# A change to a kernel

A Trainium2 kernel in raw Bass. Each change is traced through the code before it is run; then its result is given, and at the end why.

## The inputs

From the reference program:

~~~python
D_MODEL = 2048
BATCH = 1
SEQ = 512
DEPTH = 1
HEAD_DIM = 128
GDN_HEADS = 8
GDN_WIDTH = GDN_HEADS * HEAD_DIM
GDN_CONV = 4
GDN_CHUNK = 64
MOBA_HEADS = 8
MOBA_WIDTH = MOBA_HEADS * HEAD_DIM
MOBA_BLOCK = 256
MOBA_TOPK = 3
MOBA_QCHUNK = 32
ROPE_THETA = 10000.0
EPS = 1e-6
N_BRANCH = 2
SPLIT_SIZES = [3 * GDN_WIDTH, GDN_WIDTH, GDN_HEADS, GDN_HEADS,
               3 * MOBA_WIDTH, MOBA_WIDTH, N_BRANCH * D_MODEL]
SPLIT_POINTS = [int(s) for s in np.cumsum(SPLIT_SIZES)[:-1]]
IN_COLS = int(sum(SPLIT_SIZES))
kernel_name = "hybrid_gdn_moba_gated_merge"
_drawn_inputs = setup_inputs
def setup_inputs(seed: int = 0) -> dict:
    key = jax.random.key(seed)
    ks = jax.random.split(key, 14)
    f32 = jnp.float32
    x = jax.random.normal(ks[0], (BATCH, SEQ, D_MODEL), f32)
    norm_w = 1.0 + 0.02 * jax.random.normal(ks[1], (DEPTH, D_MODEL), f32)
    w_in = jax.random.normal(ks[2], (DEPTH, D_MODEL, IN_COLS), f32) * D_MODEL ** -0.5
    gdn_conv_w = jax.random.normal(ks[3], (DEPTH, GDN_CONV, 3 * GDN_WIDTH), f32) * GDN_CONV ** -0.5
    gdn_a_log = jnp.log(jax.random.uniform(ks[4], (DEPTH, GDN_HEADS), f32, 1.0, 16.0))
    dt = jnp.exp(jax.random.uniform(ks[5], (DEPTH, GDN_HEADS), f32, np.log(1e-3), np.log(1e-1)))
    gdn_dt_bias = dt + jnp.log(-jnp.expm1(-dt))
    gdn_norm_w = 1.0 + 0.02 * jax.random.normal(ks[6], (DEPTH, HEAD_DIM), f32)
    moba_q_norm_w = 1.0 + 0.02 * jax.random.normal(ks[7], (DEPTH, HEAD_DIM), f32)
    moba_k_norm_w = 1.0 + 0.02 * jax.random.normal(ks[8], (DEPTH, HEAD_DIM), f32)
    w_out_gdn = jax.random.normal(ks[9], (DEPTH, GDN_WIDTH, D_MODEL), f32) * GDN_WIDTH ** -0.5
    w_out_moba = jax.random.normal(ks[10], (DEPTH, MOBA_WIDTH, D_MODEL), f32) * MOBA_WIDTH ** -0.5
    w_o = jax.random.normal(ks[11], (DEPTH, D_MODEL, D_MODEL), f32) * D_MODEL ** -0.5
    return {"x": x, "norm_w": norm_w, "w_in": w_in, "gdn_conv_w": gdn_conv_w,
            "gdn_a_log": gdn_a_log, "gdn_dt_bias": gdn_dt_bias, "gdn_norm_w": gdn_norm_w,
            "moba_q_norm_w": moba_q_norm_w, "moba_k_norm_w": moba_k_norm_w,
            "w_out_gdn": w_out_gdn, "w_out_moba": w_out_moba, "w_o": w_o}
def setup_inputs(seed=0):
    import zlib
    import numpy as np
    out = dict(_drawn_inputs(seed))
    spreads = {}
    factors = {'norm_w': 5.157, 'gdn_norm_w': 8.0, 'moba_q_norm_w': 8.0, 'moba_k_norm_w': 8.0}
    for name, (base, spread) in spreads.items():
        noise = np.random.default_rng([zlib.crc32(name.encode()), seed]).standard_normal(out[name].shape)
        drawn = base * np.exp(spread * noise) if base else spread * noise
        out[name] = __import__('jax').numpy.asarray(drawn.astype(out[name].dtype))
    for name, factor in factors.items():
        out[name] = (out[name] * factor).astype(out[name].dtype)
    return out
~~~

## The kernel

This version passes the check below. Parts that the changes do not touch are left out, as marked.

~~~python
from contextlib import ExitStack
import numpy as np
import concourse.bass as bass
from concourse import mybir
F32 = mybir.dt.float32
F32R = mybir.dt.float32r
ALU = mybir.AluOpType
ACT = mybir.ActivationFunctionType
AX_X = mybir.AxisListType.X
P = 128
D = 2048
T = 512
NT = T // P
KT = D // P
H = 8
# ... lines 16 to 22 left out
COL_GATE = COL_MOBA + 4 * W
# ... lines 24 to 28 left out
NW = len(STRIPES)
N1 = NW * H
BA_G = 11
X_SPLIT = 3 * D // 4
HALF = T // 2
COLS = 512
UK = 2
UNIT = UK * COLS
RINGS = 4
SLOT_A, SLOT_B, SLOT_C = range(3)
NP = 7
P11, P12, PS1, PS2, PS4, PS3, P22 = range(NP)
# ... lines 41 to 43 left out
G_QUADS, Y_QUADS, W_QUADS = 4, 4, 2
Y0, YB, W0 = G_QUADS, G_QUADS + 2, G_QUADS + Y_QUADS
NQ = W0 + W_QUADS
BLOCK_E, BLOCK_ROW, BLOCK_COL = (0, 2, 1, 0), (0, 0, 1, 1), (0, 1, 1, 0)
BLOCK_PRODUCT = (P12, PS4, PS3, P22)
LEAD = RINGS
def ku(q):
    return 2 if Y0 <= q < W0 else 4
def unit(q, p=0, j=0):
    return sum(NP * ku(i) for i in range(q)) + p * ku(q) + j
def ended(q, p):
    return unit(q, p, ku(q) - 1) + 1
def formed(q, i, j):
    return sum(4 * ku(b) for b in range(q)) + i * ku(q) + j + 1
def op_loads(q, j, slot, nth):
    quads = sum(j < ku(b) for b in range(q))
    before = (1, N1 // RING, 1)[slot]
    return 16 * (before + (2, 1, 3)[slot] * quads + nth + 1)
def place(n):
    for q in range(NQ):
        if n < unit(q + 1):
            p, j = divmod(n - unit(q), ku(q))
            return q, p, j
# ... lines 67 to 76 stand in the diff
         unit(3, P22, 0): (OF_A, PS2), unit(4, P11, 0): (OF_A, PS4), unit(4, P11, 1): (OF_A, PS3),
         unit(4, P12, 1): (OF_A, P22),
         unit(4, PS4, 0): (OF_B, P11), unit(4, PS4, 1): (OF_B, P12), unit(4, PS3, 0): (OF_B, PS1),
# ... lines 80 to 87 left out
SEMS = """
# ... lines 89 to 97 left out
 vT_mm vb ks_mm vbk vn_mm vn st_mm st o_mm o_sq o_hi o_lo o_ss o_ln o_rn o_1 o_2 o_out
 zclamp zsig zs
 b_sq b_hi b_lo b_ss b_ln b_rn b_n b_cos b_sinlo b_sinhi b_rope bvT_mm bvT
# ... lines 101 to 107 stand in the diff
    xs = x[0]
    outs = out[0]
    w_in3 = w_in[0].rearrange("(k p) c -> p k c", p=P)
    wg3 = w_out_gdn[0].rearrange("(k p) c -> p k c", p=P)
    wm3 = w_out_moba[0].rearrange("(k p) c -> p k c", p=P)
# ... lines 113 to 118 stand in the diff
        def sb(name, shape, dt=F32, at=ctx):
            return at.enter_context(nc.sbuf_tensor(name, shape, dt))
# ... lines 121 to 130 left out
        h_hi32, h_hi = sb_both("h_hi", [P, KT, T], ctx)
        h_lo32, h_lo = sb_both("h_lo", [P, KT, T], ctx)
        late = ExitStack()
        ops = sb("operands", [P, 3, 4, UNIT], at=late)
# ... lines 135 to 137 left out
        late = ExitStack()
        E = [sb(f"e_block{i}", [P, 2, COLS], at=late) for i in range(3)]
        late.close()
        sg = sb("sg", [P, 2, 2, T])
# ... lines 142 to 144 left out
        lnscale = sb("lnscale", [P, 1])
        ones_f = sb("ones_f", [P, P])
# ... lines 147 to 152 stand in the diff
        ba = mgt[:, 0, :6 * NT * H].rearrange("p (b t h) -> p b t h", b=6, t=NT)
        alog, dtb = mgt[:, 1, 0:H], mgt[:, 1, H:2 * H]
        ssx, rsx = mgt[:, 1, 2 * H:2 * H + NT], mgt[:, 1, 2 * H + NT:2 * H + 2 * NT]
        late = ExitStack()
        ring_hi = sb("ring_hi", [P, RINGS, UNIT], F32R, at=late)
        ring_lo = sb("ring_lo", [P, RINGS, UNIT], F32R, at=late)
        S32, S = sb_both("sums", [P, 3, 2, 8, HALF], late)
# ... lines 160 to 227 left out
        def sums(i, which):
            return S[:, i, (which, 1 - which, which)[i]]
        def sums32(i):
            return S32[:, i, (1, 0, 1)[i]]
        def region(arr, kh, th):
            return arr[:, 8 * kh:8 * kh + 8, th * HALF:(th + 1) * HALF]
        hi, lo, sm = (h_hi, h_hi32), (h_lo, h_lo32), (S, S32)
        regions = (((hi, 0, 0), (lo, 0, 0), (hi, 1, 0), (lo, 1, 0), (hi, 0, 1), (lo, 0, 1), (lo, 1, 1)),
                   ((sm, 0, 0), (sm, 0, 1), (sm, 1, 0), (sm, 1, 1), (hi, 1, 1), (hi, 1, 0), (hi, 0, 1)))
        def branch_part(b, p, which, f32=False):
            both, i, j = regions[b][p]
            arr = both[1 if f32 else 0]
            full = arr[:, i, j] if both is sm else region(arr, i, j)
            return full[:, 4 * which:4 * which + 4, :]
        def stage(b):
# ... lines 243 to 253 stand in the diff
            kh, th = {P11: (0, 0), P12: (1, 0), PS3: (0, 1), P22: (1, 1)}[p]
            return region(h_hi, kh, th)[:, k, tok], region(h_lo, kh, th)[:, k, tok]
        def right(q, kb, cb, j):
            k = kb * UK * ku(q) + UK * j
            if q < Y0:
                src, c = w_in3, COL_GATE + 2 * COLS * q
            elif q < W0:
                src, c = (wg3, wm3)[(q - Y0) // 2], 2 * COLS * (q % 2)
            else:
                src, c = wo3, 2 * COLS * (q - W0)
# ... lines 264 to 273 left out
        op_loaded = ((s["x_loaded0"], s["x_loaded1"], s["x_loaded2"], s["x_loaded3"]),
# ... lines 275 to 278 left out
        x_res = (s["x_res0"], s["x_res1"], s["x_res2"])
# ... lines 280 to 283 left out
        def _(sp):
# ... lines 285 to 366 left out
            def load_gate(q, i):
# ... lines 368 to 375 left out
                if q >= YB:
# ... lines 377 to 379 left out
                    sp.dma_start(part_tile(b), m_dram[q - YB, i]).then_inc(gate_loaded[b % 2], 16)
            def load_x(q, i):
# ... lines 382 to 388 left out
                sp.dma_start(E[e][:], token_block(xs, q, i)).then_inc(x_res[e], 16)
            def quad_loads(q):
# ... lines 391 to 397 left out
                if q == Y0 - 1:
                    sp.wait_ge(s["pe_unit"], ended(q, PS1))
                    sp.wait_ge(s["o_out"], 16 * H)
                    sp.dma_start(stage(0), o_dram[0:H].rearrange("k p t -> p k t")).then_inc(s["stage_a"], 16)
# ... lines 402 to 412 left out
                if q == Y0 - 1:
                    sp.wait_ge(s["pe_unit"], ended(q, PS4))
                    sp.wait_ge(s["ob_out"], 16 * H)
                    sp.dma_start(stage(1), o_dram[H:].rearrange("k p t -> p k t")).then_inc(s["stage_b"], 16)
                if Y0 <= q < W0:
                    load_gate(q, 3)
                if q + 1 < NQ:
# ... lines 420 to 428 stand in the diff
        def _(pool):
# ... lines 430 to 442 left out
            def head(h, p):
# ... lines 444 to 449 stand in the diff
                        .then_inc(s["ob_out"], 16)
                pool.wait_ge(s["Ln"], h + 1)
# ... lines 452 to 457 stand in the diff
                    pool.wait_ge(s["s_mm"], 4 * h)
# ... lines 459 to 492 stand in the diff
                    pool.wait_ge(s["g_sig"], 3 * (4 * q + i) + 3)
                    pool.dma_start(g_dram[q, i], flat(E[e])).then_inc(e_stored[e], 16)
                elif q < YB:
                    pool.wait_ge(s["y_g"], 4 * (q - Y0) + i + 1)
                    pool.dma_start(m_dram[q - Y0, i], flat(E[e])).then_inc(e_stored[e], 16)
# ... lines 498 to 537 stand in the diff
        def _(pe):
            def products(slot, k0, k1):
# ... lines 540 to 547 left out
                if k1 == KT:
                    mm.then_inc(s["win_done"], 1)
            def products_half(slot, half):
                tok = slice(half * T // 2, (half + 1) * T // 2)
# ... lines 552 to 629 left out
            def ma(h, k):
                src = (xb, xa, xb)[k]
# ... lines 632 to 717 left out
            def head(h, p):
# ... lines 719 to 816 left out
            def beta_alpha(half):
                tok = slice(half * T // 2, (half + 1) * T // 2)
# ... lines 819 to 863 left out
            last = H - 1
# ... lines 865 to 895 left out
            def product_unit(q, p, j):
# ... lines 897 to 902 left out
                for t in range(2):
# ... lines 904 to 906 left out
                    for kk in range(UK):
                        k = UK * j + kk
                        c = slice(kk * COLS, (kk + 1) * COLS)
                        a_hi, a_lo = left(q, p, k, t)
# ... lines 911 to 953 left out
        def _(act):
# ... lines 955 to 1077 left out
            def head(h, p):
# ... lines 1079 to 1144 left out
            last = H - 1
# ... lines 1146 to 1196 left out
            def op_hi(n):
# ... lines 1198 to 1200 left out
                else:
                    act.wait_ge(s["pe_unit"], n - LEAD + 1)
                if p in (P11, P12, PS4):
                    act.wait_ge(op_loaded[SOURCE[p]][j], op_loads(q, j, SOURCE[p], (P11, P12, PS4).index(p) // 2))
                else:
                    act.wait_ge(s["t_formed"], formed(q, (PS1, PS2, PS3, P22).index(p), j))
                act.activation(ring_hi[:, n % RINGS, :], ops[:, SOURCE[p], j, :], ACT.Copy).then_inc(s["op_hi"], 1)
            head(last, last - 1)
            def copy_out(q, p):
                e = {P11: 0, PS1: 1, PS2: 2, PS3: 0}[p]
                act.wait_ge(s["pe_unit"], ended(q, p))
                if p == PS3:
                    if q < YB:
                        act.wait_ge(e_stored[0], stored(q, 0))
                    else:
                        act.wait_ge(s["yT_mm"], 4 * (q - YB) + 1)
                elif q > 0:
# ... lines 1218 to 1220 left out
                    else:
                        act.wait_ge(s["yT_mm"], 4 * (q - 1 - YB) + i + 1)
                for t in range(2):
                    act.activation(E[e][:, t, :], bank[2 * PAIR[p] + t][:], ACT.Copy).then_inc(s["e_copy"], 1)
# ... lines 1225 to 1228 left out
            def merged_copy(q, i):
                b = 4 * (q - YB) + i
                act.wait_ge(s["yT_mm"], b + 1)
                k = 8 * (q - YB) + 4 * BLOCK_COL[i]
                tok = slice(BLOCK_ROW[i] * HALF, (BLOCK_ROW[i] + 1) * HALF)
                for d in range(2):
# ... lines 1235 to 1280 stand in the diff
                else:
                    act.wait_ge(s["a_step"], STEP_AT[phase, p])
                    src = branch_part(b, p, 1, True)
                act.wait_ge(s["pe_unit"], PART_FREE[b][p])
                act.activation(branch_part(b, p, 0), src, ACT.Copy).then_inc(s["a_hi"], 1)
# ... lines 1286 to 1288 left out
            op_hi(2)
            zsig(last, 1)
            op_hi(3)
# ... lines 1292 to 1298 stand in the diff
            pTc(last, 1)
            op_hi(6)
# ... lines 1301 to 1306 stand in the diff
                            unit(W0, PS1, 2): PS2, unit(W0, PS2, 1): PS4, unit(W0, PS2, 3): PS3,
                            unit(W0, PS4, 1): P22}
            for n in range(8, N_UNITS):
                op_hi(n)
                for q in range(W0):
# ... lines 1312 to 1314 left out
                    for i in range(4):
                        if q < Y0 and n == ended(q, BLOCK_PRODUCT[i]) + LEAD + 1:
                            gate_sigmoid(q, i)
# ... lines 1318 to 1328 stand in the diff
                    merged_hi(merged_hi_at[n])
        @block.vector
        def _(dve):
# ... lines 1332 to 1338 left out
            def cgrow(h):
                dve.wait_ge(s["cgrow_mm"], h + 1)
                dve.wait_ge(s["cg_dts"], h)
                for t in range(NT):
                    dve.scalar_tensor_tensor(dT[:, tile4(t)], G2[:, tile4(t)], hcol[:, HC_CG, t:t + 1],
                                             plane(C_DMASK), ALU.subtract, ALU.add).then_inc(s["cg_arg"], 1)
# ... lines 1345 to 1363 left out
            def sq_lo(h, c):
                k = ("gk", "gq")[c]
                dve.wait_ge(s["sq_hi"], 2 * h + c + 1)
                dve.tensor_tensor(rawc_r[k][:, 4:], rawc[k][:, 4:], onorm_r[:].bitcast(F32), ALU.subtract).then_inc(s["sq_lo"], 1)
# ... lines 1368 to 1467 left out
            def b_norm(h, c):
                r, w = ((kr, R_KW), (qr, R_QW))[c]
                x_ = pt[:, c, :]
                lo, hi = slice(0, P // 2), slice(P // 2, P)
# ... lines 1472 to 1483 left out
                dve.tensor_tensor(r[:], r[:], pt[:, 3, :], ALU.add).then_inc(s["b_rope"], 1)
            def bvTs(h):
                dve.wait_ge(s["bvT_mm"], h + 1)
                dve.wait_ge(s["pv_mm"], h)
                dve.tensor_copy(vT[:], A2[:]).then_inc(s["bvT"], 1)
            def softmax_max(h, t):
                ps = (A0, A1)[t % 2]
                dve.wait_ge(s["s_mm"], 4 * h + t + 1)
# ... lines 1492 to 1504 left out
            def attn_out(h):
                dve.wait_ge(s["pv_mm"], h + 1)
                dve.wait_ge(s["zs"], 2 * h + 2)
                dve.tensor_tensor(pr1[:], A0[:], zB[:], ALU.mult).then_inc(s["ob"], 1)
            def head(h, p):
                n = h * NW
                if p is None:
# ... lines 1512 to 1519 left out
                    sq_lo(h, 0)
# ... lines 1521 to 1526 stand in the diff
                    zclamp(p, 1)
                    softmax_max(p, 1)
                    softmax_norm(p, 0)
# ... lines 1530 to 1535 stand in the diff
                    conv(h, 0)
                    split(n + 2, 2)
# ... lines 1538 to 1543 stand in the diff
                kT(h)
                silu(h, 1)
# ... lines 1546 to 1551 stand in the diff
                split(n + 4, 0)
# ... lines 1553 to 1560 stand in the diff
                ma(h, 0)
# ... lines 1562 to 1569 stand in the diff
                b_lo(h, 0)
# ... lines 1571 to 1587 left out
            last = H - 1
# ... lines 1589 to 1605 left out
            dve.tensor_tensor(w16s[:, :, 1, :], w16[:], w16s[:, :, 0, :].bitcast(F32), ALU.subtract).then_inc(s["w16_lo"], 1)
# ... lines 1607 to 1614 left out
            def decays():
# ... lines 1616 to 1620 left out
                dve.tensor_tensor(ab, ab, parts[:, :, 1, :], ALU.add).then_inc(s["hc_set"], 1)
# ... lines 1622 to 1631 left out
            def cumulated():
# ... lines 1633 to 1638 left out
                dve.tensor_tensor(ba[:, 3], ba[:, 2], ba[:, 1], ALU.subtract).then_inc(s["ba_step"], 1)
            def head_columns():
# ... lines 1641 to 1643 left out
                for kind, b in ((HC_G, 5), (HC_CG, 1), (HC_B, 0), (HC_KD, 3), (HC_GL, 2)):
                    dve.tensor_copy(hc[:, :, kind, :], ba[:, b].rearrange("p t h -> p h t")).then_inc(s["hc_set"], 1)
                for kind, b in ((HC_NB, 0), (HC_NBE, 4)):
# ... lines 1647 to 1652 stand in the diff
            def op_lo(n):
                q, p, j = place(n)
                dve.wait_ge(s["op_hi"], n + 1)
# ... lines 1656 to 1659 left out
                dve.tensor_tensor(ring_lo[:, n % RINGS, :], ops[:, SOURCE[p], j, :],
                                  ring_hi[:, n % RINGS, :].bitcast(F32), ALU.subtract).then_inc(s["op_lo"], 1)
            head(last, last - 1)
# ... lines 1663 to 1669 stand in the diff
            def block_add(q, i):
                e, p = BLOCK_E[i], BLOCK_PRODUCT[i]
                dve.wait_ge(s["pe_unit"], ended(q, p))
# ... lines 1673 to 1680 left out
                elif q < W0:
                    b = 4 * (q - Y0) + i
                    dve.wait_ge(gate_loaded[b % 2], 16 * (b // 2 + 1 + max(0, b // 2 - 3)))
                    dve.tensor_tensor(flat(E[e]), flat(E[e]), gate_tile(b), ALU.mult).then_inc(s["y_g"], 1)
# ... lines 1685 to 1726 stand in the diff
                if p == PS1:
                    a_step(n, dst, st21, st22, ALU.add)
                elif p == PS2:
# ... lines 1730 to 1734 left out
            def branch_lo(phase, p):
                b = phase - OF_A
                if p in (P11, P12, P22):
                    src = stage_part(b, *{P11: (0, 0), P12: (1, 0), P22: (1, 1)}[p])
                else:
# ... lines 1740 to 1785 stand in the diff
            op_lo(5)
            softmax_max(last, 3)
# ... lines 1788 to 1797 stand in the diff
                               unit(4, PS2, 0): (OF_B, PS1), unit(4, PS2, 1): (OF_B, PS2),
                               unit(4, PS4, 0): (OF_B, PS4), unit(5, PS4, 1): (OF_B, PS3)}
            branch_lo_at = {unit(3, PS3, 2): (OF_A, P11), unit(3, PS3, 3): (OF_A, P12), unit(3, P22, 0): (OF_A, PS1),
# ... lines 1801 to 1805 left out
            for n in range(8, N_UNITS):
                q, p, j = place(n)
                op_lo(n)
                for qb in range(NQ):
                    for pb in range(NP):
                        if n == ended(qb, pb) + LEAD - 1:
                            if qb >= W0 and pb in (P11, PS1, PS2, PS3):
# ... lines 1813 to 1829 stand in the diff
                    branch_lo(*branch_lo_at[n])
                if n == unit(W0 - 1, PS1, 0):
                    merged_lo(P11)
# ... lines 1833 to 1853 stand in the diff
                    merged_lo(PS3)
                elif n == unit(W0, PS4, 2):
# ... lines 1856 to 1886 left out
        args.append(nc.dram_tensor(name, a.shape, mybir.dt.from_np(a.dtype), kind="ExternalInput").ap())
# ... lines 1888 to 1891 left out
~~~

## The check

Each version is built for the chip and then run in the instruction-level simulator with its race detector on. The run must end, and the outputs must be finite and agree with the reference within bounds. A version can fail by a data race, a semaphore race, a deadlock, NaN or inf, wrong values, a read of memory that it has not written, or a refusal by the build. The simulator fills memory that was never written with NaN and refuses most reads of bytes that still belong to an earlier tile.

## Change 1, to the kernel above

~~~diff
--- before.py
+++ after.py
@@ -67,10 +67,9 @@
     return NQ, 0, n - unit(NQ)
 N_UNITS = unit(NQ)
 OWN, OF_A, OF_B, OF_MERGED = range(4)
-STEP_AT = {(OWN, PS1): 3, (OWN, PS2): 5, (OWN, PS4): 7,
-           (OF_A, PS1): 8, (OF_A, PS2): 9, (OF_A, PS4): 10, (OF_A, PS3): 11,
-           (OF_B, PS1): 12, (OF_B, PS2): 13, (OF_B, PS4): 14, (OF_B, PS3): 15,
-           (OF_MERGED, PS1): 17, (OF_MERGED, PS2): 19, (OF_MERGED, PS4): 21}
+STEP_AT = {(OF_A, PS1): 11, (OF_A, PS2): 12, (OF_A, PS4): 13, (OF_A, PS3): 14,
+           (OF_B, PS1): 15, (OF_B, PS2): 16, (OF_B, PS4): 17, (OF_B, PS3): 18,
+           (OF_MERGED, PS1): 20, (OF_MERGED, PS3): 21, (OF_MERGED, PS2): 22, (OF_MERGED, PS4): 23}
 PART_FREE = ((ended(3, P11), ended(3, P11), ended(3, P12), ended(3, P12), ended(3, PS3), ended(3, PS3), ended(3, P22)),
              (ended(3, PS1), ended(3, PS1), ended(3, PS2), ended(3, PS2), ended(3, P22), ended(5, PS1), ended(5, PS4)))
 HI_AT = {unit(3, PS3, 0): (OF_A, P11), unit(3, PS3, 1): (OF_A, P12), unit(3, PS3, 2): (OF_A, PS1),
@@ -101,7 +100,7 @@
  s_mm s_mask s_max s_nmax s_exp s_rec s_norm pT_mm pT pv_mm ob ob_out
  t_formed op_hi op_lo pe_unit e_copy c_add g_clamp g_sig y_g y_sum yT_mm mg_copy
  gate_loaded0 gate_loaded1 x_res0 x_res1 x_res2
- e_stored0 e_stored1 e_stored2 stage_a stage_b a_step a3_step a_hi a_lo
+ e_stored0 e_stored1 e_stored2 stage_a stage_b a_step own_stored a_hi a_lo
 """.split()
 def hybrid_layer(nc, x, norm_w, w_in, gdn_conv_w, gdn_a_log, gdn_dt_bias, gdn_norm_w, moba_q_norm_w,
                  moba_k_norm_w, w_out_gdn, w_out_moba, w_o, consts, rope, out):
@@ -113,6 +112,7 @@
     wo3 = w_o[0].rearrange("(k p) c -> p k c", p=P)
     o_dram = nc.dram_tensor("branch_outputs", (2 * H, P, T), F32, kind="Internal").ap()
     g_dram = nc.dram_tensor("gates", (G_QUADS, 4, P, 2 * COLS), F32, kind="Internal").ap()
+    own_dram = nc.dram_tensor("row_sums", (4, P, 8, HALF), F32, kind="Internal").ap()
     m_dram = nc.dram_tensor("branch_a", (2, 4, P, 2 * COLS), F32, kind="Internal").ap()
     ctx = ExitStack()
     with ctx:
@@ -147,6 +147,7 @@
         ones = sb("ones", [P, P], F32R)
         mean = sb("mean", [P, P], F32R)
         chan = sb("chan", [P, P])
+        own = sg[:].rearrange("p a b t -> p (a b t)").rearrange("p (k t) -> p k t", t=HALF)
         zB, zt = mgt[:, 0, :], mgt[:, 1, :]
         baT = sg[:4 * H, 0, 0, :]
         ab = mgt[:, 1, P:P + NT * 2 * H].rearrange("p (t c) -> p t c", t=NT)
@@ -243,11 +244,23 @@
             return S32[:, 2 * b].rearrange("p h k t -> p (h k t)").rearrange("p (k t) -> p k t", t=T)
         def stage_part(b, kh, th):
             return stage(b)[:, 4 * kh:4 * kh + 4, th * HALF:(th + 1) * HALF]
+        def merged_hi_plane(p):
+            return {P11: region(h_hi, 0, 0), P12: region(h_hi, 1, 0), PS1: S[:, 0, 0], PS2: S[:, 1, 0], PS4: S[:, 1, 1],
+                    PS3: region(h_hi, 0, 1), P22: region(h_hi, 1, 1)}[p]
+        def merged_lo_plane(p):
+            return {P11: S[:, 2, 0], P12: S[:, 2, 1], PS1: S[:, 0, 1], PS2: region(h_lo, 0, 0), PS4: region(h_lo, 1, 0),
+                    PS3: region(h_lo, 0, 1), P22: region(h_lo, 1, 1)}[p]
+        def merged_f32(p):
+            return {P11: region(h_lo32, 0, 0), P12: region(h_lo32, 1, 0), PS1: region(h_hi32, 1, 1),
+                    PS2: region(h_lo32, 0, 0), PS4: region(h_lo32, 1, 0), PS3: region(h_lo32, 0, 1),
+                    P22: region(h_lo32, 1, 1)}[p]
         def left(q, p, k, t):
             tok = slice(t * P, (t + 1) * P)
             if Y0 <= q < W0:
                 b = (q - Y0) // 2
                 return branch_part(b, p, 0)[:, k, tok], branch_part(b, p, 1)[:, k, tok]
+            if q >= W0:
+                return merged_hi_plane(p)[:, k, tok], merged_lo_plane(p)[:, k, tok]
             if p in (PS1, PS2, PS4):
                 i = (PS1, PS2, PS4).index(p)
                 return sums(i, 0)[:, k, tok], sums(i, 1)[:, k, tok]
@@ -420,9 +433,20 @@
                     load_third(q + 1)
                     if q + 1 == W0:
                         load_second(q + 1)
+            def load_own(i, dst, sem):
+                sp.wait_ge(s["own_stored"], 16 * 4)
+                sp.dma_start(dst, own_dram[i]).then_inc(sem, 16)
             load_first(0)
             load_third(0)
+            sp.wait_ge(s["o_out"], 16 * H)
+            load_own(0, sums32(0), s["stage_a"])
             load_second(0)
+            sp.wait_ge(s["s_mm"], 4 * H)
+            sp.wait_ge(s["b_rope"], 2 * H)
+            load_own(1, sums32(1), s["stage_b"])
+            load_own(2, sums32(2), x_res[1])
+            sp.wait_ge(s["win_done"], N1)
+            load_own(3, region(h_lo32, 0, 1), x_res[2])
             for q in range(NQ):
                 quad_loads(q)
         @block.gpsimd
@@ -444,6 +468,8 @@
                 pool.wait_ge(s["cg_dt"], h + 1)
                 pool.wait_ge(s["n3_mm"], h)
                 pool.tensor_tensor(q4(dTs), q4(dT), over(plane(C_STRICT)), ALU.mult).then_inc(s["cg_dts"], 1)
+                if h is last:
+                    store_own(0)
                 if p is not None:
                     pool.wait_ge(s["ob"], h)
                     pool.dma_start(o_dram[bass.ds(p + H, 1)].rearrange("o p t -> p (o t)"), pr1[:])\
@@ -452,6 +478,10 @@
                 pool.wait_ge(s["ma_mm"], 3 * h)
                 pool.tensor_tensor(q4(lm[1]), q4(Ln), over(plane(C_L32)), ALU.mult).then_inc(s["L32m"], 1)
                 pool.tensor_tensor(q4(lm[2]), q4(Ln), over(plane(C_L64)), ALU.mult).then_inc(s["L64m"], 1)
+                if h is last:
+                    store_own(1)
+                    store_own(2)
+                    store_own(3)
                 pool.wait_ge(s["rope_loaded"], 16)
                 for c, r in ((0, kr), (1, qr)):
                     pool.wait_ge(s["b_n"], 2 * h + c + 1)
@@ -459,34 +489,16 @@
                     pool.tensor_tensor(r[:], pt[:, c, :], cos, ALU.mult).then_inc(s["b_cos"], 1)
                 pool.wait_ge(s["o_2"], h + 1)
                 pool.dma_start(o_dram[bass.ds(h, 1)].rearrange("o p t -> p (o t)"), o1[:]).then_inc(s["o_out"], 16)
+            last = H - 1
+            def store_own(i):
+                pool.wait_ge(s["a_step"], (3, 5, 7, 10)[i])
+                pool.dma_start(own_dram[i], own).then_inc(s["own_stored"], 16)
             head(0, None)
-            with pool.Fori(1, H) as i:
+            with pool.Fori(1, H - 1) as i:
                 head(i, i - 1)
+            head(last, last - 1)
             pool.wait_ge(s["ob"], H)
             pool.dma_start(o_dram[2 * H - 1], pr1[:]).then_inc(s["ob_out"], 16)
-            def form_t1(q):
-                for j in range(ku(q)):
-                    pool.wait_ge(op_loaded[SLOT_A][j], op_loads(q, j, SLOT_A, 0))
-                    pool.wait_ge(op_loaded[SLOT_B][j], op_loads(q, j, SLOT_B, 0))
-                    pool.tensor_tensor(ops[:, SLOT_B, j, :], ops[:, SLOT_B, j, :], ops[:, SLOT_A, j, :], ALU.subtract)\
-                        .then_inc(s["t_formed"], 1)
-            def form_t2(q):
-                for j in range(ku(q)):
-                    pool.wait_ge(op_loaded[SLOT_C][j], op_loads(q, j, SLOT_C, 1))
-                    pool.wait_ge(s["op_lo"], unit(q, PS1, j) + 1)
-                    pool.tensor_tensor(ops[:, SLOT_B, j, :], ops[:, SLOT_C, j, :], ops[:, SLOT_B, j, :], ALU.subtract)\
-                        .then_inc(s["t_formed"], 1)
-            def form_t3(q):
-                for j in range(ku(q)):
-                    pool.wait_ge(op_loaded[SLOT_A][j], op_loads(q, j, SLOT_A, 1))
-                    pool.tensor_tensor(ops[:, SLOT_A, j, :], ops[:, SLOT_A, j, :], ops[:, SLOT_C, j, :], ALU.subtract)\
-                        .then_inc(s["t_formed"], 1)
-            def form_t4(q):
-                for j in range(ku(q)):
-                    pool.wait_ge(op_loaded[SLOT_C][j], op_loads(q, j, SLOT_C, 2))
-                    pool.wait_ge(s["t_formed"], formed(q, 1, j))
-                    pool.tensor_tensor(ops[:, SLOT_C, j, :], ops[:, SLOT_C, j, :], ops[:, SLOT_B, j, :], ALU.subtract)\
-                        .then_inc(s["t_formed"], 1)
             def store_block(q, i):
                 e = BLOCK_E[i]
                 if q < Y0:
@@ -498,40 +510,9 @@
                 elif q >= W0:
                     pool.wait_ge(s["c_add"], 2 * (4 * q + i) + 2)
                     pool.dma_start(token_block(outs, q, i), E[e][:]).then_inc(e_stored[e], 16)
-            a21, a21l, a21h = region(h_lo32, 0, 1), region(h_lo, 0, 1).bitcast(F32), region(h_hi, 0, 1).bitcast(F32)
-            a11h, a11l = region(h_hi, 0, 0).bitcast(F32), region(h_lo, 0, 0).bitcast(F32)
-            def own_s3():
-                pool.wait_ge(s["win_done"], N1)
-                pool.wait_ge(s["a_step"], 2)
-                pool.tensor_tensor(a21, a21l, a11l, ALU.subtract).then_inc(s["a3_step"], 1)
-                pool.wait_ge(s["a3_step"], 1)
-                pool.tensor_tensor(a21, a21, a21h, ALU.add).then_inc(s["a3_step"], 1)
-                pool.wait_ge(s["a3_step"], 2)
-                pool.tensor_tensor(a21, a21, a11h, ALU.subtract).then_inc(s["a3_step"], 1)
-            def merged_s3():
-                pool.wait_ge(s["a_step"], STEP_AT[OF_MERGED, PS1])
-                pool.wait_ge(s["a_lo"], 4 + 2 * NP + 1)
-                pool.tensor_tensor(a21, a21, a11h, ALU.subtract).then_inc(s["a3_step"], 1)
-                pool.wait_ge(s["a3_step"], 4)
-                pool.tensor_tensor(a21, a21, a11l, ALU.subtract).then_inc(s["a3_step"], 1)
-            form_t1(0)
-            own_s3()
             for q in range(NQ):
-                if q > 0:
-                    store_block(q - 1, 3)
-                form_t2(q)
-                if q == W0:
-                    merged_s3()
-                form_t3(q)
-                store_block(q, 0)
-                form_t4(q)
-                if q + 1 < NQ and q + 1 != W0:
-                    form_t1(q + 1)
-                store_block(q, 1)
-                store_block(q, 2)
-                if q + 1 == W0:
-                    form_t1(q + 1)
-            store_block(NQ - 1, 3)
+                for i in range(4):
+                    store_block(q, i)
             for e in range(3):
                 pool.wait_ge(e_stored[e], stored(NQ - 3, (3, 2, 1)[e]))
         @block.tensor
@@ -1235,46 +1216,34 @@
                     act.activation(h_lo32[:, k + 2 * d:k + 2 * d + 2, tok],
                                    bank[6 + d][:].rearrange("p (d t) -> p d t", d=2), ACT.Copy)\
                         .then_inc(s["mg_copy"], 1)
-            def sums_hi(phase, p):
-                i = (PS1, PS2, PS4).index(p)
-                act.wait_ge(s["a_step"], STEP_AT[phase, p])
-                if phase == OWN:
-                    act.wait_ge((s["o_ss"], s["pv_mm"], s["ob_out"])[i], (H, H, 16 * H)[i])
-                    src = sums32(i)
-                else:
-                    act.wait_ge(s["pe_unit"], ended(W0 - 1, PS2 if p == PS2 else P11))
-                    act.wait_ge(s["a_lo"], 4 + 2 * NP)
-                    src = sums32(2 if p == PS1 else i)
-                act.activation(sums(i, 0), src, ACT.Copy).then_inc(s["a_hi"], 1)
-            def quarter_hi(kh, th):
-                act.activation(region(h_hi, kh, th), region(h_lo32, kh, th), ACT.Copy).then_inc(s["a_hi"], 1)
-            def own_s3_hi():
-                act.wait_ge(s["a3_step"], 3)
-                act.wait_ge(s["win_done"], N1)
-                quarter_hi(0, 1)
+            def own_hi(p):
+                src, dst = {PS1: (sums32(0), sums(0, 0)), PS2: (sums32(1), sums(1, 0)), PS4: (sums32(2), sums(2, 0)),
+                            PS3: (region(h_lo32, 0, 1), region(h_hi, 0, 1))}[p]
+                act.wait_ge({PS1: s["stage_a"], PS2: s["stage_b"], PS4: x_res[1], PS3: x_res[2]}[p], 16)
+                if p == PS1:
+                    act.wait_ge(s["o_ss"], H)
+                elif p == PS2:
+                    act.wait_ge(s["pv_mm"], H)
+                elif p == PS4:
+                    act.wait_ge(s["ob_out"], 16 * H)
+                else:
+                    act.wait_ge(s["win_done"], N1)
+                act.activation(dst, src, ACT.Copy).then_inc(s["a_hi"], 1)
             def merged_hi(p):
-                if p == P11:
-                    act.wait_ge(s["mg_copy"], 4)
-                    act.wait_ge(s["pe_unit"], ended(YB - 1, P11))
-                    quarter_hi(0, 0)
-                elif p == P12:
-                    act.wait_ge(s["mg_copy"], 12)
-                    act.wait_ge(s["pe_unit"], ended(W0 - 1, PS3))
-                    quarter_hi(1, 0)
-                elif p == PS3:
-                    act.wait_ge(s["a3_step"], 5)
-                    act.wait_ge(s["pe_unit"], ended(W0 - 1, P22))
-                    quarter_hi(0, 1)
-                elif p == P22:
-                    act.wait_ge(s["mg_copy"], 16)
-                    act.wait_ge(s["pe_unit"], ended(W0 - 1, PS4))
-                    quarter_hi(1, 1)
-                else:
-                    sums_hi(OF_MERGED, p)
+                if p in (P11, P12, P22):
+                    act.wait_ge(s["mg_copy"], {P11: 4, P12: 12, P22: 16}[p])
+                else:
+                    act.wait_ge(s["a_step"], STEP_AT[OF_MERGED, p])
+                if p == P22:
+                    act.wait_ge(s["a_lo"], 4 + 2 * NP + 3)
+                act.wait_ge(s["pe_unit"], {P11: ended(YB - 1, P11), P12: ended(W0 - 1, PS3), PS1: ended(W0 - 1, P11),
+                                           PS2: ended(W0 - 1, PS1), PS4: ended(W0 - 1, PS2), PS3: ended(W0 - 1, P22),
+                                           P22: ended(W0 - 1, PS4)}[p])
+                act.activation(merged_hi_plane(p), merged_f32(p), ACT.Copy).then_inc(s["a_hi"], 1)
             def branch_hi(phase, p):
                 b = phase - OF_A
                 if p in (P11, P12, P22):
-                    act.wait_ge(s["stage_a" if b == 0 else "stage_b"], 16)
+                    act.wait_ge(s["stage_a" if b == 0 else "stage_b"], 32)
                     if b == 1:
                         act.wait_ge(s["a_lo"], 4 + NP)
                     src = stage_part(b, *{P11: (0, 0), P12: (1, 0), P22: (1, 1)}[p])
@@ -1292,7 +1261,6 @@
             softmax(last, 0)
             op_hi(4)
             softmax(last, 1)
-            sums_hi(OWN, PS1)
             pTc(last, 0)
             op_hi(5)
             softmax(last, 2)
@@ -1301,6 +1269,7 @@
             softmax(last, 3)
             pTc(last, 2)
             op_hi(7)
+            own_hi(PS1)
             pTc(last, 3)
             copy_out(0, P11)
             merged_hi_at = {unit(W0 - 1, P12, 1): P11, unit(W0, P11, 3): P12, unit(W0, P12, 2): PS1,
@@ -1318,11 +1287,11 @@
                         if q >= YB and n == ended(q, BLOCK_PRODUCT[i]) + LEAD + 2:
                             merged_copy(q, i)
                 if n == unit(0, PS1, 1):
-                    sums_hi(OWN, PS2)
+                    own_hi(PS2)
                 if n == unit(0, PS2, 1):
-                    sums_hi(OWN, PS4)
+                    own_hi(PS4)
                 if n == unit(0, PS2, 3):
-                    own_s3_hi()
+                    own_hi(PS3)
                 if n in HI_AT:
                     branch_hi(*HI_AT[n])
                 if n in merged_hi_at:
@@ -1521,6 +1490,9 @@
                     cgrow(h)
                 else:
                     columns(h)
+                    if h is last:
+                        own_step(1)
+                        own_step(2)
                     split(n + 1, 1)
                     cgrow(h)
                     softmax_max(p, 0)
@@ -1530,6 +1502,8 @@
                     zmul(p, 1)
                     softmax_max(p, 2)
                     softmax_norm(p, 1)
+                    if h is last:
+                        own_step(3)
                     softmax_max(p, 3)
                     softmax_norm(p, 2)
                     softmax_norm(p, 3)
@@ -1538,6 +1512,8 @@
                     silu(h, 0)
                     attn_out(p)
                     sq_lo(h, 0)
+                    if h is last:
+                        own_step(4)
                 conv(h, 1)
                 norm(h, 0)
                 split(n + 3, 3)
@@ -1546,6 +1522,8 @@
                 kk(h)
                 sq_lo(h, 1)
                 UT(h)
+                if h is last:
+                    own_step(5)
                 norm(h, 1)
                 LT(h)
                 qk(h)
@@ -1553,8 +1531,12 @@
                 n1(h)
                 conv(h, 2)
                 n2(h)
+                if h is last:
+                    own_step(6)
                 silu(h, 2)
                 n3(h)
+                if h is last:
+                    own_step(7)
                 n4(h)
                 vTs(h)
                 zclamp(h, 0)
@@ -1562,8 +1544,14 @@
                 split(n + 5, 1)
                 zmul(h, 0)
                 mb(h, 0)
+                if h is last:
+                    own_step(8)
                 ma(h, 1)
+                if h is last:
+                    own_step(9)
                 mb(h, 1)
+                if h is last:
+                    own_step(10)
                 ma(h, 2)
                 mb(h, 2)
                 split(n + 6, 2)
@@ -1647,6 +1635,37 @@
                     dve.tensor_scalar(hc[:, :, kind, :], ba[:, b].rearrange("p t h -> p h t"), -1.0, None, ALU.mult)\
                         .then_inc(s["hc_set"], 1)
                 dve.wait_ge(s["hc_set"], 2 + NHC)
+            a11h, a11l = region(h_hi, 0, 0).bitcast(F32), region(h_lo, 0, 0).bitcast(F32)
+            a12h, a12l = region(h_hi, 1, 0).bitcast(F32), region(h_lo, 1, 0).bitcast(F32)
+            a21h, a21l = region(h_hi, 0, 1).bitcast(F32), region(h_lo, 0, 1).bitcast(F32)
+            a22h, a22l = region(h_hi, 1, 1).bitcast(F32), region(h_lo, 1, 1).bitcast(F32)
+            def a_step(n, dst, a, b, op):
+                dve.wait_ge(s["a_step"], n - 1)
+                dve.tensor_tensor(dst, a, b, op).then_inc(s["a_step"], 1)
+            def own_step(n):
+                if n == 1:
+                    dve.tensor_tensor(own, a21h, a22h, ALU.add).then_inc(s["a_step"], 1)
+                elif n == 2:
+                    a_step(2, own, own, a21l, ALU.add)
+                elif n == 3:
+                    a_step(3, own, own, a22l, ALU.add)
+                elif n == 4:
+                    dve.wait_ge(s["own_stored"], 16)
+                    a_step(4, own, own, a11h, ALU.subtract)
+                elif n == 5:
+                    a_step(5, own, own, a11l, ALU.subtract)
+                elif n == 6:
+                    dve.wait_ge(s["own_stored"], 32)
+                    a_step(6, own, a12h, own, ALU.subtract)
+                elif n == 7:
+                    a_step(7, own, own, a12l, ALU.add)
+                elif n == 8:
+                    dve.wait_ge(s["own_stored"], 48)
+                    a_step(8, own, a21h, a11h, ALU.subtract)
+                elif n == 9:
+                    a_step(9, own, own, a21l, ALU.add)
+                else:
+                    a_step(10, own, own, a11l, ALU.subtract)
             head(0, None)
             with dve.Fori(1, H - 1) as i:
                 head(i, i - 1)
@@ -1663,7 +1682,7 @@
             def residual(q, p):
                 e, nth = {P11: (0, 1), PS1: (1, 1), PS2: (2, 1), PS3: (0, 2)}[p]
                 dve.wait_ge(s["pe_unit"], ended(q, p))
-                dve.wait_ge(x_res[e], 16 * ((2 if e == 0 else 1) * (q - W0) + nth))
+                dve.wait_ge(x_res[e], 16 * ((2, 1, 1)[e] * (q - W0) + nth + (0, 1, 1)[e]))
                 for t in range(2):
                     dve.tensor_tensor(E[e][:, t, :], bank[2 * PAIR[p] + t][:], E[e][:, t, :], ALU.add)\
                         .then_inc(s["e_copy"], 1)
@@ -1685,42 +1704,18 @@
                     if q >= YB:
                         dve.wait_ge(s["y_g"], b + 1)
                         dve.tensor_tensor(flat(E[e]), flat(E[e]), part_tile(b), ALU.add).then_inc(s["y_sum"], 1)
-            a11h, a11l = region(h_hi, 0, 0).bitcast(F32), region(h_lo, 0, 0).bitcast(F32)
-            a12h, a12l = region(h_hi, 1, 0).bitcast(F32), region(h_lo, 1, 0).bitcast(F32)
-            a21h, a21l = region(h_hi, 0, 1).bitcast(F32), region(h_lo, 0, 1).bitcast(F32)
-            a22h, a22l = region(h_hi, 1, 1).bitcast(F32), region(h_lo, 1, 1).bitcast(F32)
-            merged21, merged22 = region(h_lo32, 0, 1), region(h_lo32, 1, 1)
-            def a_step(n, dst, a, b, op):
-                dve.wait_ge(s["a_step"], n - 1)
-                dve.tensor_tensor(dst, a, b, op).then_inc(s["a_step"], 1)
-            def own_step(n):
-                if n == 1:
-                    dve.wait_ge(s["o_out"], 16 * H)
-                    dve.tensor_tensor(sums32(0), a21h, a22h, ALU.add).then_inc(s["a_step"], 1)
-                elif n == 2:
-                    a_step(2, sums32(0), sums32(0), a21l, ALU.add)
-                elif n == 3:
-                    a_step(3, sums32(0), sums32(0), a22l, ALU.add)
-                elif n == 4:
-                    dve.wait_ge(s["s_mm"], 4 * H)
-                    a_step(4, sums32(1), sums32(0), a11h, ALU.subtract)
-                elif n == 5:
-                    a_step(5, sums32(1), sums32(1), a11l, ALU.subtract)
-                elif n == 6:
-                    a_step(6, sums32(2), a12h, sums32(1), ALU.subtract)
-                else:
-                    a_step(7, sums32(2), sums32(2), a12l, ALU.add)
             def lo_part(n, dst, src, hi):
                 dve.wait_ge(s["a_hi"], n)
                 dve.tensor_tensor(dst, src, hi.bitcast(F32), ALU.subtract).then_inc(s["a_lo"], 1)
-            def sums_lo(n, i, src):
-                lo_part(n, sums(i, 1), src, sums(i, 0))
-            def quarter_lo(n, kh, th):
-                lo_part(n, region(h_lo, kh, th), region(h_lo32, kh, th), region(h_hi, kh, th))
+            def own_lo(p):
+                hi, lo, src = {PS1: (sums(0, 0), sums(0, 1), sums32(0)), PS2: (sums(1, 0), sums(1, 1), sums32(1)),
+                               PS4: (sums(2, 0), sums(2, 1), sums32(2)),
+                               PS3: (region(h_hi, 0, 1), region(h_lo, 0, 1), region(h_lo32, 0, 1))}[p]
+                lo_part(p - 1, lo, src, hi)
             def branch_step(phase, p):
                 b = phase - OF_A
                 dst, n = branch_part(b, p, 1, True), STEP_AT[phase, p]
-                dve.wait_ge(s["stage_a" if b == 0 else "stage_b"], 16)
+                dve.wait_ge(s["stage_a" if b == 0 else "stage_b"], 32)
                 dve.wait_ge(s["pe_unit"], PART_FREE[b][p])
                 st11, st12 = stage_part(b, 0, 0), stage_part(b, 1, 0)
                 st21, st22 = stage_part(b, 0, 1), stage_part(b, 1, 1)
@@ -1740,46 +1735,75 @@
                     src = branch_part(b, p, 1, True)
                 lo_part(4 + NP * b + p + 1, branch_part(b, p, 1), src, branch_part(b, p, 0))
             def merged_step(n):
-                if n == 16:
+                a11, a12, s1 = merged_f32(P11), merged_f32(P12), merged_f32(PS1)
+                a21, a22 = region(h_lo32, 0, 1), merged_f32(P22)
+                if n == 19:
                     dve.wait_ge(s["mg_copy"], 14)
-                    dve.wait_ge(s["a_hi"], 4 + 2 * NP)
-                    a_step(16, sums32(2)[:, 4:8], merged21[:, 4:8], merged22[:, 4:8], ALU.add)
-                elif n == 17:
+                    dve.wait_ge(s["pe_unit"], ended(W0 - 1, PS4))
+                    a_step(19, s1[:, 4:8], a21[:, 4:8], a22[:, 4:8], ALU.add)
+                elif n == 20:
                     dve.wait_ge(s["mg_copy"], 16)
-                    a_step(17, sums32(2)[:, 0:4], merged21[:, 0:4], merged22[:, 0:4], ALU.add)
-                elif n == 18:
-                    dve.wait_ge(s["pe_unit"], ended(W0 - 1, PS2))
-                    a_step(18, sums32(1), sums32(2), a11h, ALU.subtract)
-                elif n == 19:
-                    dve.wait_ge(s["a_lo"], 4 + 2 * NP + 1)
-                    a_step(19, sums32(1), sums32(1), a11l, ALU.subtract)
-                elif n == 20:
-                    a_step(20, sums32(2), a12h, sums32(1), ALU.subtract)
-                else:
-                    dve.wait_ge(s["a_lo"], 4 + 2 * NP + 2)
-                    a_step(21, sums32(2), sums32(2), a12l, ALU.add)
+                    a_step(20, s1[:, 0:4], a21[:, 0:4], a22[:, 0:4], ALU.add)
+                elif n == 21:
+                    a_step(21, a21, a21, a11, ALU.subtract)
+                elif n == 22:
+                    dve.wait_ge(s["a_hi"], 4 + 2 * NP + 1)
+                    a_step(22, a11, a21, a22, ALU.add)
+                else:
+                    dve.wait_ge(s["a_hi"], 4 + 2 * NP + 2)
+                    a_step(23, a12, a12, a11, ALU.subtract)
             def merged_lo(p):
-                n = 4 + 2 * NP + p + 1
                 if p == PS1:
                     dve.wait_ge(s["pe_unit"], ended(W0 - 1, P12))
-                    sums_lo(n, 0, sums32(2))
-                elif p == PS2:
-                    sums_lo(n, 1, sums32(1))
-                elif p == PS4:
-                    sums_lo(n, 2, sums32(2))
-                else:
-                    quarter_lo(n, *{P11: (0, 0), P12: (1, 0), PS3: (0, 1), P22: (1, 1)}[p])
+                lo_part(4 + 2 * NP + p + 1, merged_lo_plane(p), merged_f32(p), merged_hi_plane(p))
+            def form_t1(q, j):
+                dve.wait_ge(op_loaded[SLOT_A][j], op_loads(q, j, SLOT_A, 0))
+                dve.wait_ge(op_loaded[SLOT_B][j], op_loads(q, j, SLOT_B, 0))
+                dve.tensor_tensor(ops[:, SLOT_B, j, :], ops[:, SLOT_B, j, :], ops[:, SLOT_A, j, :], ALU.subtract)\
+                    .then_inc(s["t_formed"], 1)
+            def form_t2(q, j):
+                dve.wait_ge(op_loaded[SLOT_C][j], op_loads(q, j, SLOT_C, 1))
+                dve.wait_ge(s["op_hi"], unit(q, PS1, j) + 1)
+                dve.wait_ge(s["t_formed"], formed(q, 0, j))
+                dve.tensor_tensor(ops[:, SLOT_B, j, :], ops[:, SLOT_C, j, :], ops[:, SLOT_B, j, :], ALU.subtract)\
+                    .then_inc(s["t_formed"], 1)
+            def form_t3(q, j):
+                dve.wait_ge(op_loaded[SLOT_A][j], op_loads(q, j, SLOT_A, 1))
+                dve.tensor_tensor(ops[:, SLOT_A, j, :], ops[:, SLOT_A, j, :], ops[:, SLOT_C, j, :], ALU.subtract)\
+                    .then_inc(s["t_formed"], 1)
+            def form_t4(q, j):
+                dve.wait_ge(op_loaded[SLOT_C][j], op_loads(q, j, SLOT_C, 2))
+                dve.wait_ge(s["t_formed"], formed(q, 1, j))
+                dve.tensor_tensor(ops[:, SLOT_C, j, :], ops[:, SLOT_C, j, :], ops[:, SLOT_B, j, :], ALU.subtract)\
+                    .then_inc(s["t_formed"], 1)
+            def forms(q, p, j):
+                if p == (P12 if q == W0 else P11) and q > 0:
+                    form_t1(q, j)
+                late = 0 if ku(q) == 4 else 1
+                if late and (p, j) == (PS1, 1):
+                    form_t2(q, 0)
+                elif late and (p, j) == (PS2, 0):
+                    form_t2(q, 1)
+                elif not late and p == PS1:
+                    form_t2(q, j)
+                if p == PS2:
+                    form_t3(q, j)
+                if late and (p, j) == (PS3, 1):
+                    form_t4(q, 0)
+                elif late and (p, j) == (P22, 0):
+                    form_t4(q, 1)
+                elif not late and p == PS3:
+                    form_t4(q, j)
             op_lo(1)
-            own_step(1)
-            own_step(2)
-            own_step(3)
             zclamp(last, 1)
             op_lo(2)
+            form_t1(0, 0)
             softmax_max(last, 0)
             zmul(last, 1)
             op_lo(3)
             softmax_norm(last, 0)
             softmax_max(last, 1)
+            form_t1(0, 1)
             op_lo(4)
             softmax_max(last, 2)
             softmax_norm(last, 1)
@@ -1788,10 +1812,10 @@
             softmax_norm(last, 2)
             op_lo(6)
             softmax_norm(last, 3)
-            own_step(4)
+            form_t1(0, 2)
             op_lo(7)
-            sums_lo(1, 0, sums32(0))
-            own_step(5)
+            form_t1(0, 3)
+            own_lo(PS1)
             attn_out(last)
             branch_steps_at = {unit(3, PS3, 0): (OF_A, PS1), unit(3, PS3, 1): (OF_A, PS2),
                                unit(3, P22, 3): (OF_A, PS4), unit(4, P11, 0): (OF_A, PS3),
@@ -1813,17 +1837,14 @@
                                 residual(qb, pb)
                             if pb in BLOCK_PRODUCT:
                                 block_add(qb, BLOCK_PRODUCT.index(pb))
+                forms(q, p, j)
                 if q == 0:
-                    if (p, j) == (PS1, 1):
-                        own_step(6)
-                    elif (p, j) == (PS1, 2):
-                        sums_lo(2, 1, sums32(1))
-                    elif (p, j) == (PS2, 0):
-                        own_step(7)
+                    if (p, j) == (PS1, 2):
+                        own_lo(PS2)
                     elif (p, j) == (PS2, 2):
-                        sums_lo(3, 2, sums32(2))
+                        own_lo(PS4)
                     elif (p, j) == (PS4, 0):
-                        quarter_lo(4, 0, 1)
+                        own_lo(PS3)
                 if n in branch_steps_at:
                     branch_step(*branch_steps_at[n])
                 if n in branch_lo_at:
@@ -1833,21 +1854,19 @@
                 elif n == unit(W0, P11, 3):
                     merged_lo(P12)
                 elif n == unit(W0, P12, 1):
-                    merged_step(16)
+                    merged_step(19)
                 elif n == unit(W0, P12, 2):
-                    merged_step(17)
+                    merged_step(20)
                 elif n == unit(W0, P12, 3):
                     merged_lo(PS1)
                 elif n == unit(W0, PS1, 0):
-                    merged_step(18)
+                    merged_step(21)
                 elif n == unit(W0, PS1, 1):
-                    merged_step(19)
+                    merged_step(22)
                 elif n == unit(W0, PS1, 2):
-                    merged_step(20)
+                    merged_step(23)
                 elif n == unit(W0, PS1, 3):
                     merged_lo(PS2)
-                elif n == unit(W0, PS2, 0):
-                    merged_step(21)
                 elif n == unit(W0, PS2, 2):
                     merged_lo(PS4)
                 elif n == unit(W0, PS4, 0):
~~~

### Trace

1. Hunks in order.
- `STEP_AT` is renumbered: OWN leaves, OF_A starts at 11, OF_MERGED ends at 23.
- `a3_step` gives way to `own_stored`. DRAM gains `row_sums`, and `own` views `sg`.
- New merged planes are defined and `left` uses them for `q >= W0`.
- SP gains four `load_own` calls on `stage_a`, `stage_b`, `x_res[1]`, `x_res[2]`.
- Pool gains `store_own`, peels the last head, and loses all `form_t*`, `own_s3` and `merged_s3`.
- ACT gains `own_hi` and a new `merged_hi`. The `stage` waits become 32.
- DVE computes the own sums inside head 7, takes over the forms, and gets new merged steps 19 to 23.

2. Shape and naming. `sg` holds 2*2*512 = 2048 words per partition and `own` is 8*256 = 2048, contiguous. `own_dram[i]` and `S32[:, i, j]` are both [P, 8, 256]. `last` is 7 when `head(last, last - 1)` runs, while a loop register is never `last`, so the steps are emitted once. `own_step` is defined before `head(0, None)`. The new tensor ops use SBUF in fp32, which is legal on DVE.

3. Are the four sums right? Steps 1-3 give a21+a22 in hi and lo parts. Steps 4-5 subtract a11. Steps 6-7 form a12 minus that. Steps 8-10 give a21-a11. These match the removed formulas, and each step after the first waits `a_step` n-1.

4. Can a store read a half-overwritten `own`? Store 0 waits `a_step` 3 and step 4 waits `own_stored` 16. Store 1 waits 5 and step 6 waits 32. Store 2 waits 7 and step 8 waits 48. Store 3 waits 10. Only one store is in flight at a time, so each multiple of 16 is exact. The Trainium skill's DMA page asks for the full increment before data counts as landed, and that holds here.

5. Do Pool and DVE lock in head 7? Pool reaches `store_own(0)` after `cg_dts`; DVE has issued `cgrow` and then step 3 without needing later Pool work in the printed lines. Pool then needs `ob` 7, from `attn_out(p)`, which precedes step 4. Store 1 follows `Ln` 8, and DVE passes `LT(h)` before step 6. Store 3 needs step 10, reached before the printed `b_lo(h, 0)`. No cycle appears.

6. Who else uses `sg`? `baT` is an early use. The bodies that define the gate tiles are left out. The SP queue waits 64 on `own_stored` before quad loads, so later SP loads follow the stores. Whether a head helper touches `sg` is in left-out lines.

7. Are SP destinations free? `load_own(0)` keeps the old `o_out` 128 wait. `load_own(1)` keeps `s_mm` 32 and adds `b_rope` 16. `load_own(3)` waits `win_done`, and the DVE readers of a21l finished before `own_stored` 64. `load_own(2)` targets `S32[:, 2, 1]`, formerly written by DVE during quad 0 after `attn_out(last)`; it now has only `s_mm`, `b_rope` and the stores before it. The occupant of that plane is not printed. It is the least covered access.

8. Shared semaphore counts. `own_hi` waits 16 on each of the four. Branch waits are 32, own plus stage. `residual` adds one to engines 1 and 2: at q = 8, nth = 1, 16*(0+1+1) = 32. E0 is untouched. Later loads on those semaphores come after quad-level waits that follow the own copies.

9. `own_lo`: `p - 1` gives PS1 1, PS2 2, PS4 3, PS3 4, the order in which ACT runs `own_hi`. For each, dst equals src in place, and the hi copy is finished through `a_hi`. Branch steps start at 11 and wait 10.

10. Form order. `formed` expects t1, t2, t3, t4, each over all j. For ku = 4: t1 at P11 (P12 for q = 8), t2 at PS1, t3 at PS2, t4 at PS3. For ku = 2: t2(0) at (PS1,1), t2(1) at (PS2,0) before t3(0), t3(1) at (PS2,1), t4(0) at (PS3,1), t4(1) at (P22,0). Quad 0 issues its four t1 by hand before n = 8. Counts agree.

11. Is slot B overwritten too soon by t2? ACT's read is closed by `op_hi` at `unit(q, PS1, j) + 1`. DVE's own `op_lo` read stands earlier on the same engine; `form_t2` has no wait on `op_lo`. For ku = 2, t2 comes a unit later. T1's write is covered by `formed(q, 0, j)`.

12. Can a form block DVE for ever? `form_t1(0, 0)` needs `load_second(0)`, behind `o_out` 128, which the old `own_step(1)` also awaited at this place. T2 needs slot C's second load, whose source op ends at P12, already issued by DVE. T4 needs the third load after PS4. At q = 8, `residual(8, P11)` falls at unit(8)+7, before `form_t1(8, 3)`; it hangs only if SP places `load_x(8, 0)` behind a wait for that t1. SP's order inside `quad_loads` is left out.

13. Merged planes. Blocks finish at `mg_copy` 4, 8, 12, 14, 16. Step 19 writes `h_hi32(1,1)` in columns 4:8 after 14 and after `ended(7, PS4)`, branch B's last use of that region. Step 20 waits 16. Step 21 makes a21-a11. Step 22 writes a11 = S3+a22 after `a_hi` 19, and P11's low part already sits in `S[:, 2, 0]`. Step 23 writes a12-S2 after `a_hi` 20. The algebra equals the old sums.

14. Reuse by PE. PS1 goes to `S[:,0,0]` and `S[:,0,1]`, freed by `ended(7,P11)` and `ended(7,P12)`. PS2 to `S[:,1,0]` after PS1, PS4 to `S[:,1,1]` after PS2, P12 to `h_hi(1,0)` after PS3, PS3 to `h_hi(0,1)` after P22. P22's high copy over the S1 source waits `a_lo` 21, exactly `merged_lo(PS1)`. Low parts of PS2 and PS4 are in place, after step 23 has read S2.

15. Merged interleaving. ACT's `merged_copy(7, 3)` falls at unit(8)+6, the unit where step 20 waits 16; `merged_hi(PS1)` then waits 20 after that copy. ACT's PS2 copy at (PS1,2) follows step 22 at (PS1,1). No cross wait results.

16. Weighing: no printed line yields a certain fault. The riskiest new access is `load_own(2)` into `sums32(2)`, ordered by `pool`'s stores, `s_mm` and the deliberately added `b_rope` wait. The unseen SP order at q = 8 is the next risk. The forecast is a pass, with a data race as the likeliest alternative.

Verdict before the run: it passes the check (chance of passing: 69 in 100).

### Result

The version passed the check. It also gave the right result on a Trainium2 chip.

## Why change 1 passed

A near version failed with a data race:

~~~text
RaceCondition: Single-core race (core 0)
READ(h_lo) without proper synchronization with prior op WRITE(h_lo_r) which is DVE instruction #1267, but this READ is only synchronized with DVE instructions through #1260.
Prior Instruction I-9151 : DVE TensorTensor wait:S[a_hi]>=22 out=[dt.float32r@h_lo_r_set:[[8192, 128], [512, 8], [1, 256]]] in=[dt.float32@h_lo_set:[[8192, 128], [512, 8], [1, 256]], dt.float32@sums_r_set+4096:[[12288, 128], [1, 2048]]] op=AluOpType.subtract  update:S[a_lo]++1
[cut]
~~~

From that version to this one:

~~~diff
--- before.py
+++ after.py
@@ -1864,8 +1864,8 @@
                 elif n == unit(W0, PS1, 1):
                     merged_step(22)
+                elif n == unit(W0, PS1, 2):
+                    merged_step(23)
                 elif n == unit(W0, PS1, 3):
                     merged_lo(PS2)
-                elif n == unit(W0, PS2, 0):
-                    merged_step(23)
                 elif n == unit(W0, PS2, 2):
                     merged_lo(PS4)
~~~

The fragile place is the in-place reuse of `region(h_lo32, 0, 0)` in the merged phase. `merged_step(22)` puts the PS2 sum there. Two DVE instructions then want it: `a_step(23, a12, a12, a11, ALU.subtract)` reads the whole sum, and `merged_lo(PS2)` replaces it with its low part, since `merged_lo_plane(PS2)` and `merged_f32(PS2)` are the same bytes. Here `merged_step(23)` stands at `unit(W0, PS1, 2)` and `merged_lo(PS2)` at `unit(W0, PS1, 3)`, so the read comes first. `merged_lo(PS2)` waits only for `a_hi` 22, and that copy waits for `a_step` 22, so only program order puts step 23's read first.

The near version ran step 23 at `unit(W0, PS2, 0)`, after the overwrite. Its prior write waits `a_hi` >= 22, which is 4 + 14 + 3 + 1 for PS2, and its input at `sums_r_set+4096` is `S[:, 1, 0]`. The printed part of the message names no reader. It is step 23: that is the only instruction that the diff moves, it reads these bytes, and no wait on `a_lo` covers that write. The rule comes from the message, and the skill's Vector page agrees that the DRAIN after each op does not make a same-engine read after write safe: here it needs a wait or an explicit drain. By the code, such a wait would still have left step 23 subtracting a residue instead of the PS2 sum (not run).

The trace in hindsight. The forecast was right. Step 14 decided it, briefly: "after step 23 has read S2" is the order that the near version broke, though neither the two unit positions nor the missing `a_lo` wait is given.

Step 7 is false in "it now has only `s_mm`, `b_rope` and the stores": `sp.wait_ge(s["o_out"], 16 * H)`, value 128, also stands earlier on the same SP queue. Step 8's "engines 1 and 2" are buffers E[1] and E[2]. Step 13's "Blocks finish at mg_copy 4, 8, 12, 14, 16" is false: each of eight blocks adds 2, giving 2, 4, 6 and so on to 16.

Steps 6, 7, 8 and 12 rested partly on left-out lines. The pass settles their doubts about `sg`, `load_own(2)` and the SP order for the checker. Step 16 ranked `load_own(2)` above this reuse.

To carry over. When a change lets a high/low split overwrite its own fp32 source, list every later reader of the full value and check at least that each is issued before the low-part write, and waited for where it is on another engine, because a reader after that write gets the low part, and a wait on an earlier step's count does not cover that write.
